# A change to a kernel

A Trainium2 kernel in raw Bass. Each change is traced through the code before it is run; then its result is given, and at the end why.

## The inputs

From the reference program:

~~~python
D_MODEL = 1024
BATCH = 1
SEQ = 512
DEPTH = 2
GRID_W = 64
CTX_LEN = 256
BRANCH_W = D_MODEL // 2
N_BRANCH = 3
M_HEADS = 4
M_DV = BRANCH_W // M_HEADS
M_DQK = M_DV // 2
M_CHUNK = 128
M_INIT = -1e30
POOL_GROUPS = 4
POOL_GC = BRANCH_W // POOL_GROUPS
POOL_WINDOWS = (2, 4, 8, 16)
NA_HEADS = 8
NA_DH = BRANCH_W // NA_HEADS
NA_KH = 8
NA_KW = 16
N_EXPERTS = 16
EXPERT_FF = D_MODEL
EC_FACTOR = 2
ROPE_BASE = 10000.0
RMS_EPS = 1e-6
N_MOD = 6
SPLIT_SIZES = (M_HEADS * M_DQK, M_HEADS * M_DQK, M_HEADS * M_DV, M_HEADS * M_DV, 4 * M_HEADS,
               POOL_GROUPS * POOL_GC, NA_HEADS * NA_DH, NA_HEADS * NA_DH, NA_HEADS * NA_DH,
               N_BRANCH * D_MODEL)
PROJ_W = sum(SPLIT_SIZES)
kernel_name = 'hybrid_mlstm_pool_natten_ecmoe_dit'
_drawn_inputs = setup_inputs
def setup_inputs(seed: int = 0) -> dict:
    key = jax.random.key(seed)
    ks = jax.random.split(key, 20)
    f32 = jnp.float32
    def nrm(k, shape, scale):
        return jax.random.normal(k, shape, f32) * scale
    D = D_MODEL
    lin = jnp.linspace(3.0, 6.0, M_HEADS, dtype=f32)
    gb_base = jnp.zeros((4, M_HEADS), f32).at[1].set(lin).at[3].set(lin)
    return {
        'x': nrm(ks[0], (BATCH, SEQ, D), 1.0),
        'c': nrm(ks[1], (BATCH, D), 1.0),
        'ctx': nrm(ks[2], (BATCH, CTX_LEN, D), 1.0),
        'c_ctx': nrm(ks[3], (D,), 1.0),
        'norm_gain': 1.0 + nrm(ks[4], (DEPTH, 4, D), 0.05),
        'ada_w': nrm(ks[5], (DEPTH, D, N_MOD * D), 0.5 * D ** -0.5),
        'ada_b': nrm(ks[6], (DEPTH, N_MOD * D), 0.02),
        'w_in': nrm(ks[7], (DEPTH, D, PROJ_W), D ** -0.5),
        'mlstm_gate_bias': gb_base[None] + nrm(ks[8], (DEPTH, 4, M_HEADS), 0.1),
        'pool_w': nrm(ks[9], (DEPTH, POOL_GROUPS, POOL_GC, POOL_GC), POOL_GC ** -0.5),
        'pool_scale': 1.0 + nrm(ks[10], (DEPTH, BRANCH_W), 0.1),
        'na_rpb': nrm(ks[11], (DEPTH, NA_HEADS, 2 * NA_KH - 1, 2 * NA_KW - 1), 0.1),
        'w_branch': nrm(ks[12], (DEPTH, N_BRANCH, BRANCH_W, D), BRANCH_W ** -0.5),
        'w_out': nrm(ks[13], (DEPTH, D, D), D ** -0.5),
        'router_w': nrm(ks[14], (DEPTH, D, N_EXPERTS), D ** -0.5),
        'w_gate': nrm(ks[15], (DEPTH, N_EXPERTS, D, EXPERT_FF), D ** -0.5),
        'w_up': nrm(ks[16], (DEPTH, N_EXPERTS, D, EXPERT_FF), D ** -0.5),
        'w_down': nrm(ks[17], (DEPTH, N_EXPERTS, EXPERT_FF, D), EXPERT_FF ** -0.5),
    }
def setup_inputs(seed=0):
    import zlib
    import numpy as np
    out = dict(_drawn_inputs(seed))
    spreads = {}
    factors = {'na_rpb': 3.789}
    for name, (base, spread) in spreads.items():
        noise = np.random.default_rng([zlib.crc32(name.encode()), seed]).standard_normal(out[name].shape)
        drawn = base * np.exp(spread * noise) if base else spread * noise
        out[name] = __import__('jax').numpy.asarray(drawn.astype(out[name].dtype))
    for name, factor in factors.items():
        out[name] = (out[name] * factor).astype(out[name].dtype)
    return out
~~~

## The kernel

This version passes the check below. Parts that the changes do not touch are left out, as marked.

~~~python
import concourse.bass as bass
from concourse import mybir
from contextlib import ExitStack
F32 = mybir.dt.float32
F32R = mybir.dt.float32r
U32 = mybir.dt.uint32
ALU = mybir.AluOpType
ACT = mybir.ActivationFunctionType
AX = mybir.AxisListType
D, S, CTX, DEPTH = 1024, 512, 256, 2
TOK = S + CTX
P = 128
KD = D // P
LT, CT = S // P, CTX // P
NT = LT + CT
# ... lines 16 to 23 left out
NE, FF = 16, 1024
# ... lines 25 to 53 left out
    half = DK // 2
# ... lines 55 to 64 left out
def build(nc, A, out):
    ctx = ExitStack()
    with ctx:
# ... lines 68 to 70 left out
        def sem(name):
            if name not in made:
                made[name] = ctx.enter_context(nc.semaphore(name))
            return made[name]
        def dram(name, shape):
            return nc.dram_tensor(name, shape, F32, kind="Internal").ap()
# ... lines 77 to 84 left out
        zone = sb("zone", ZW)
# ... lines 86 to 97 left out
        def cut(area, off, pattern=None, width=None, parts=P, **k):
            ap = area[0:parts, off:off + width]
            return ap.rearrange(pattern, **k) if pattern else ap
# ... lines 101 to 194 left out
        xn = cut(zone, 12288, "p (t d) -> p t d", 6144, t=NT)
        h2T = cut(zone, 18432, "p (k t) -> p k t", 6144, k=KD)
        junk = cut(zone, 24600, None, 1024)
        affn = cut(zone, 24600, "p (t e) -> p t e", NT * NE, t=NT)
        affT = cut(zone, 24700, None, TOK, parts=NE)
        tv = cut(zone, 25500, None, 96, parts=NE)
        ti = cut(zone, 25600, None, 96, parts=NE).bitcast(U32)
        tif = cut(zone, 25700, None, 96, parts=NE)
        gidx = cut(zone, 25800, None, NE + 2).bitcast(U32)
        icur = cut(zone, 25820, None, 1).bitcast(U32)
        twide = cut(zone, 26100, "p (x g n) -> p x g n", 512, parts=NE, x=2, g=2)
        gval = cut(zone, 25822, "p (g e) -> p g e", 2 * NE, g=2)
        sidx = cut(zone, 25854, "p (g e) -> p g e", 2 * NE, g=2).bitcast(U32)
        gcur = cut(zone, 25886, None, 2)
        iprev = cut(zone, 25888, None, 2).bitcast(U32)
        aexp = cut(zone, 25900, "p (t e) -> p t e", NT * NE, t=NT)
        asum, arec = cut(zone, 26000, None, NT), cut(zone, 26010, None, NT)
        xe = cut(zone, 18432, None, 1024)
        xeT = cut(zone, 19456, "p (k c) -> p k c", 768, k=KD)
        gsil = cut(zone, 20224, None, 768)
        hidm = cut(zone, 20992, None, 768)
# ... lines 216 to 228 stand in the diff
        def add(key, src, slot, pat, **k):
            filled[slot] += 1
            units[key] = (src, slot, filled[slot], pat, k)
        w_in, ada, wbr, wout = A["w_in"], A["ada_w"], A["w_branch"], A["w_out"]
# ... lines 233 to 235 left out
        for l in range(DEPTH):
            n = [0]
            def nxt(key, src):
                add((l,) + key, src, n[0] % 3, None)
# ... lines 240 to 250 left out
            for q in range(12):
                c = C_BG + 256 * q
                add((l, "bg", q), w_in[l][:, c:c + 256].rearrange("(k p) n -> p k n", p=P), 2 - q % 2, None)
            for j in range(2):
                add((l, "wout", j), kn512(wout[l], 512 * j), 2 - j, None)
# ... lines 256 to 258 left out
        SPLITS = [(name, half) for name in ("qk", "v", "o", "kn", "qn", "vn", "pu") for half in range(2)] \
            + [(name, q) for q in range(12) for name in ("bg", "wb")]
        NSP = len(SPLITS)
        PER = dict(half=7, h_hi=8, x_back=32, hss=1, hroot=1, m_nd=12, m_qcs=12, logit=1, aff=1, afftr=1, asub=1, aexp=1, top=1,
                   toptr=1, n3_ss=6, x_tile=6, xn_out=16, pu=4, pw_in=16, rope=4,
                   qk_tr=6, qkT=6, m_s=12, m_qc=12, m_sd=12, m_num=12,
                   m_um=12, m_D=12, m_kv=10, m_vw=10, m_C=10, mg_mm=24, mg_sg=24, mg_free=24,
                   mg_added=16, unit_done=96, br_hi=12, br_lo=12, gsil=16, hid=17, hid_T=16, hidL=16, icur=17, iprev=16, ig_free=17, xe_T=17, xeT=17, y_T=16,
                   yfm=32, ytm=17, xe_in=288, y_added=512, proj=12, proj_out=12, np=14, np_out=14, oproj=6,
# ... lines 268 to 272 left out
        def phase_end(eng, n):
            eng.drain().then_inc(sem("phase"), 1)
            eng.wait_ge(sem("phase"), 4 * n)
        NPH = 12
        def nt(l):
            return NT if l == 0 else LT
        def TW(l):
            return P * nt(l)
# ... lines 281 to 286 left out
        def near_rows(l):
            return l > 0
        SETS = [[(0, 0, 64, 2, 0), (1, 64, 32, 4, 512)], [(0, 0, 64, 2, 0)]]
# ... lines 290 to 310 left out
        def _(pe):
            mm, tr = nc.tensor.matmul, nc.tensor.transpose
            def unit(key):
                src, slot, count, _, _ = units[key]
# ... lines 315 to 347 left out
            for l in range(DEPTH):
                ph = NPH * l
                first = l == 0
                if first:
                    pe.wait_ge(sem("stage_in"), 80 * DEPTH)
# ... lines 353 to 389 left out
                def gate_sums():
# ... lines 391 to 393 left out
                    mm(b7[:, 144:192], ones[:, :], lf[:, :, 0:24], start=True, stop=True).then_inc(sem("gate_pe"), 1)
# ... lines 395 to 429 left out
                                i.then_inc(sem("half"), 1)
# ... lines 431 to 511 left out
                            i.then_inc(sem("half"), 1)
# ... lines 513 to 528 left out
                                i.then_inc(sem("half"), 1)
# ... lines 530 to 533 left out
                for half in range(2):
                    w = split_unit(l, "vn", half)
                    for t in range(NT):
# ... lines 537 to 540 left out
                        if half:
                            i.then_inc(sem("np"), 1)
                        elif t == NT - 1:
                            i.then_inc(sem("half"), 1)
# ... lines 545 to 681 left out
                def rows_of(k):
                    if near_rows(l):
                        return xe[0:ns, 512 * (k // 4) + k % 4:512 * (k // 4) + 512:4]
                    return xe[0:ns, k * P:(k + 1) * P]
                def gather_T(e, add_):
                    pe.wait_ge(sem("xe_in"), l * PER["xe_in"] + 16 * e + 16 * (1 + add_))
                    pe.sem_inc(sem("pe_turn"), 1)
# ... lines 689 to 692 left out
                def in_half(s, gi):
                    w = slot_ap(s).rearrange("p (k n) -> p k n", k=4)
                    _, c0, M, G, _ = SETS[l][gi]
                    W = D // G
                    for k in range(4 * (s % 2), 4 * (s % 2) + 4):
                        for j in range(G):
                            i = mm(bank(((2, 4), (3, 5))[s // 2][gi])[j * M:(j + 1) * M, 0:W], xeT[:, k, c0:c0 + M],
                                   w[:, k % 4, j * W:(j + 1) * W], start=(k == 0), stop=(k == KD - 1))
                    return i
                def out_half(s, gi):
                    w = slot_ap(s).rearrange("p (k n) -> p k n", k=4)
                    _, _, M, G, _ = SETS[l][gi]
                    W = D // G
                    for k in range(4 * (s % 2), 4 * (s % 2) + 4):
                        for j in range(G):
                            i = mm(bank((3, 5)[gi])[j * M:(j + 1) * M, 0:W],
# ... lines 709 to 721 stand in the diff
                            if not first:
                                i.then_inc(sem("unit_done"), 1)
                        if first:
                            i.then_inc(sem(("gate_L", "up_L")[s // 2]), 1)
# ... lines 726 to 731 stand in the diff
                    gather_T(e, 1)
                    if first:
                        pe.wait_ge(sem("hid_c"), e + 2)
                        pe.sem_inc(sem("pe_turn"), 1)
# ... lines 736 to 739 left out
                    pe.sem_inc(sem("pe_turn"), 1)
                    for s in (4, 5):
                        pe.wait_ge(w_ready(s), e * 16 + 16 * (moe_base[l][s] + 1))
                        pe.sem_inc(sem("pe_turn"), 1)
                        i = out_half(s, 0)
                        if not first:
                            i.then_inc(sem("unit_done"), 1)
                    if first:
                        pe.wait_ge(sem("hidC"), e + 1)
# ... lines 749 to 754 stand in the diff
            A_ = nc.scalar.activation
            n_link = [0]
            def link(ins):
                n_link[0] += 1
                ins.then_inc(sem("act_link"), 1)
                act.wait_ge(sem("act_link"), n_link[0])
            def split(l, h):
                _, slot, count, _, _ = units[(l,) + SPLITS[h]]
# ... lines 763 to 767 left out
            for l in range(DEPTH):
                ph = NPH * l
                first = l == 0
                def root(tag, tiles):
                    A_(ssx[:, 0:tiles], ssx[:, 0:tiles], ACT.Sqrt, bias=epsc, scale=1.0 / D).then_inc(sem(f"{tag}_ss"), 1)
                if first:
# ... lines 774 to 782 left out
                def norm_cols(tag, tiles, dst, which):
                    act.wait_ge(sem(f"{tag}_rstd"), l + 1)
                    for t in range(0, tiles, 2):
                        A_(xn[:, t, :], x_sb[:, t, :], ACT.Copy, scale=rstd[:, t:t + 1]).then_inc(sem(f"{tag}_xn"), 1)
# ... lines 787 to 798 left out
                A_(part, PS[3][:, 0:TOK], ACT.Copy).then_inc(sem("part"), 1)
# ... lines 800 to 877 left out
                A_(hss[:, 0:4 * nt(l)], hss[:, 0:4 * nt(l)], ACT.Sqrt, bias=epsc, scale=1.0 / DV).then_inc(sem("hroot"), 1)
# ... lines 879 to 890 left out
                for f in range(KB):
                    act.wait_ge(sem("np"), l * PER["np"] + g + 1)
                    A_(knT[:, f, :], PS[g % 4][:, 0:TOK], ACT.Copy).then_inc(sem("np_out"), 1)
# ... lines 894 to 897 left out
                for f in range(KB):
                    act.wait_ge(sem("np"), l * PER["np"] + g + 1)
# ... lines 900 to 908 left out
                for t in range(NT):
                    act.wait_ge(sem("np"), l * PER["np"] + g + 1)
# ... lines 911 to 916 left out
                    else:
                        A_(vctx[:, t - LT, :], bank(t), ACT.Copy).then_inc(sem("np_out"), 1)
# ... lines 919 to 941 left out
                for n, f in enumerate(POOL_ORDER):
# ... lines 943 to 946 left out
                    act.drain().then_inc(sem("pu"), 1)
# ... lines 948 to 952 left out
                def branch_hi(b, k):
                    A_(br_hi(b)[:, k, 0:TW(l)], brT[:, b, k, 0:TW(l)], ACT.Copy).then_inc(sem("br_hi"), 1)
# ... lines 955 to 960 left out
                for n in range(3 * KD):
# ... lines 962 to 970 left out
                    A_(sg[f % 2][:, 0:TW(l)], PS[(f % 2) * 2 + 1][:, 0:TW(l)], ACT.Sigmoid).then_inc(sem("mg_sg"), 1)
# ... lines 972 to 980 left out
                for t in range(nt(l) + 1):
                    if t < nt(l):
                        act.wait_ge(sem("y"), l * PER["y"] + t + 1)
                        link(A_(yjunk, PS[2 + t % 2][:, :], ACT.Square, accum_out=ss[:, t:t + 1]))
                        A_(ss[:, t:t + 1], ss[:, t:t + 1], ACT.Sqrt, bias=epsc, scale=1.0 / D).then_inc(sem("yss"), 1)
# ... lines 986 to 988 left out
                root("n2", nt(l))
                phase_end(act, ph + 10)
                norm_cols("n2", nt(l), h2T, 1)
                act.wait_ge(sem("narrow"), 2 * l + 2)
                A_(part[:, 0:TW(l)], PS[1][:, 0:TW(l)], ACT.Copy).then_inc(sem("part"), 1)
                act.wait_ge(sem("asub"), l * PER["asub"] + 1)
                A_(aexp[:, 0:nt(l)], aexp[:, 0:nt(l)], ACT.Exp).then_inc(sem("aexp"), 1)
# ... lines 996 to 998 left out
                act.drain().then_inc(sem("ytm"), 1)
                with act.Fori(0, NE) as e:
                    if first:
# ... lines 1002 to 1006 left out
                    if first:
                        act.wait_ge(sem("unit_done"), 6 * e + 2)
                        act.wait_ge(sem("hid_c"), e + 1)
                        A_(gsil[:, 512:768], bank(4)[:, 0:256], ACT.Silu).then_inc(sem("gsil_c"), 1)
# ... lines 1011 to 1017 stand in the diff
                        i = A_(ytm[:, 512:768], bank(5)[:, 0:256], ACT.Copy, scale=gcur[:, 1:2])
                    i.then_inc(sem("ytm"), 1)
# ... lines 1020 to 1026 stand in the diff
                        ada_rows(l + 1, 0, 1)
                    if t and l + 1 < DEPTH:
                        act.wait_ge(sem("x_tile"), l * PER["x_tile"] + t)
                        link(A_(junk, x_sb[:, t - 1, :], ACT.Square, accum_out=ssx[:, t - 1:t]))
                if l + 1 < DEPTH:
                    root("n1", NT)
        @block.vector
        def _(dve):
            V = nc.vector
            n_link = [0]
            def link(ins):
                n_link[0] += 1
                ins.then_inc(sem("dve_link"), 1)
                dve.wait_ge(sem("dve_link"), n_link[0])
            def ada_cols(l, g, b):
                dve.wait_ge(sem("ada_T"), 3 * l + g + 1)
                src = bank(b).rearrange("p (u q m) -> p u q m", u=4, q=4)[:, :, :, 0:2]
                link(V.tensor_tensor(modc[l][:, 16 * g:16 * g + 16, :].rearrange("p (u q) s -> p u q s", u=4), src,
                                     pcol[l][:, 48 + 16 * g:64 + 16 * g].rearrange("p (u q) -> p u q", u=4)
                                     .unsqueeze(3).to_broadcast([P, 4, 4, 2]), ALU.add))
            def in_scale(l, i):
                gcol = pcol[l][:, 16:48].rearrange("p (g k) -> p g k", g=4)
                V.tensor_copy(cS[i], modc[l][:, 24 * i:24 * i + 8, :])
                link(V.tensor_scalar(cA[i], modc[l][:, 24 * i + 8:24 * i + 16, :], 1.0, None, ALU.add))
                link(V.tensor_tensor(cA[i], cA[i], gcol[:, 2 * i, :].unsqueeze(2).to_broadcast([P, 8, 2]), ALU.mult))
# ... lines 1052 to 1063 left out
            for l in range(DEPTH):
                ph = NPH * l
                first = l == 0
                if first:
# ... lines 1068 to 1070 left out
                    dve.sem_inc(sem("pcol"), 1)
# ... lines 1072 to 1074 left out
                def norm_cols(tag, tiles, dst, which):
                    dve.wait_ge(sem(f"{tag}_ss"), l + 1)
                    link(V.reciprocal(rstd[:, 0:tiles], ssx[:, 0:tiles]))
                    dve.sem_inc(sem(f"{tag}_rstd"), 1)
# ... lines 1079 to 1081 left out
                    if tiles > LT:
                        for k in range(KD):
                            dve.wait_ge(sem(f"{tag}_T"), l * KD + k + 1)
                            V.tensor_scalar(dst[:, k, S:TOK], PS[k % 4][:, S:TOK], cA[which][:, k, 1:2],
                                            cS[which][:, k, 1:2], ALU.mult, ALU.add).then_inc(sem(f"{tag}_colC"), 1)
# ... lines 1087 to 1113 left out
                dve.drain()
# ... lines 1115 to 1125 left out
                dve.drain().then_inc(sem("gate_dve"), 1)
# ... lines 1127 to 1132 left out
                dve.drain()
# ... lines 1134 to 1136 left out
                dve.drain()
# ... lines 1138 to 1141 left out
                dve.drain().then_inc(sem("gate_dve"), 1)
                dve.wait_ge(sem("gate_pe"), gate_pe(l, "uT"))
                V.tensor_copy(uS, b7[0:64, 192:320]).then_inc(sem("gate_dve"), 1)
                for t in range(LT):
# ... lines 1146 to 1158 left out
                    V.tensor_tensor(qk_tm[:, t, :], t_rope[0], t_rope[1], ALU.add).then_inc(sem("rope"), 1)
# ... lines 1160 to 1207 left out
                dve.sem_inc(sem("hss"), 1)
                dve.wait_ge(sem("hroot"), l * PER["hroot"] + 1)
                link(V.reciprocal(hrr[:, 0:4 * nt(l)], hss[:, 0:4 * nt(l)]))
                for t in range(nt(l)):
# ... lines 1212 to 1216 left out
                    V.tensor_tensor(hfin[t % 2], hsum[:, t, :], osig[t % 2], ALU.mult).then_inc(sem("hfin"), 1)
# ... lines 1218 to 1225 left out
                def fin(grp):
                    kind, hg, b, _ = steps[grp * 2]
# ... lines 1228 to 1280 left out
                dve.drain()
                for n, gi in enumerate(POOL_ORDER):
# ... lines 1283 to 1294 left out
                    dve.drain()
# ... lines 1296 to 1307 left out
                for n in range(3 * KD):
# ... lines 1309 to 1311 left out
                    V.tensor_tensor(dst[:, 0:TW(l)], sg[f % 2][:, 0:TW(l)], PS[(f % 2) * 2][:, 0:TW(l)],
                                    ALU.mult).then_inc(sem("mg_free"), 1)
# ... lines 1314 to 1316 left out
                dve.drain().then_inc(sem("y_free"), 2)
                dve.wait_ge(sem("growS0"), l + 1)
                dve.wait_ge(sem("x_back"), l * PER["x_back"] + 16 * len(streams(l)))
                for t in range(nt(l)):
# ... lines 1321 to 1324 left out
                    V.tensor_tensor(x_sb[:, t, :], x_sb[:, t, :], ytmp[t % 2], ALU.add).then_inc(sem("y_free"), 1)
                phase_end(dve, ph + 10)
                norm_cols("n2", nt(l), h2T, 1)
                n_t = nt(l)
                dve.wait_ge(sem("logit"), l * PER["logit"] + 1)
                lg = bank(0)[:, 0:n_t * NE].rearrange("p (t e) -> p t e", t=n_t)
                link(V.tensor_reduce(asum[:, 0:n_t], lg, AX.X, ALU.max))
                V.tensor_tensor(aexp[:, 0:n_t], lg, asum[:, 0:n_t].unsqueeze(2).to_broadcast([P, n_t, NE]), ALU.subtract)\
                    .then_inc(sem("asub"), 1)
                dve.wait_ge(sem("aexp"), l * PER["aexp"] + 1)
                link(V.tensor_reduce(asum[:, 0:n_t], aexp[:, 0:n_t], AX.X, ALU.add))
                link(V.reciprocal(arec[:, 0:n_t], asum[:, 0:n_t]))
                V.tensor_tensor(affn[:, 0:n_t], aexp[:, 0:n_t], arec[:, 0:n_t].unsqueeze(2).to_broadcast([P, n_t, NE]),
                                ALU.mult).then_inc(sem("aff"), 1)
                dve.wait_ge(sem("afftr"), l * PER["afftr"] + 1)
                link(V.tensor_copy(affT[:, 0:TW(l)], PS[1][0:NE, 0:TW(l)]))
                for s, t0, cnt in streams(l):
                    rows = affT[:, t0:t0 + cnt]
                    for j in range(cnt // 64):
# ... lines 1344 to 1346 left out
                        dve.drain()
                        if j < cnt // 64 - 1:
                            link(V.match_replace(rows, tv[:, o8:o8 + 8], rows, -1.0))
                link(V.tensor_copy(tif[:, 0:nslot[l]], ti[:, 0:nslot[l]]))
                if first:
                    link(V.tensor_scalar(tif[:, 64:96], tif[:, 64:96], float(S), None, ALU.add))
                for g, (s, c0, M, G, _) in enumerate(SETS[l]):
# ... lines 1354 to 1360 stand in the diff
                ns = nslot[l]
                V.tensor_copy(gidx[0:ns, 0:NE], bank(1)[0:ns, 0:NE])
# ... lines 1363 to 1369 stand in the diff
                eA, eS = (mxA, mxS) if near_rows(l) else (cA[1], cS[1])
                def modulate(tag_e):
                    ps = PS[0][:, :].rearrange("p (k c) -> p k c", k=KD)
                    for s, c0, cw in [(0, 0, 64)] + ([(1, 64, 32)] if first else []):
                        V.tensor_tensor(xeT[:, :, c0:c0 + cw], ps[:, :, c0:c0 + cw],
                                        eA[:, :, s:s + 1].to_broadcast([P, KD, cw]), ALU.mult)
                    dve.drain()
                    for s, c0, cw in [(0, 0, 64)] + ([(1, 64, 32)] if first else []):
                        i = V.tensor_tensor(xeT[:, :, c0:c0 + cw], xeT[:, :, c0:c0 + cw],
                                            eS[:, :, s:s + 1].to_broadcast([P, KD, cw]), ALU.add)
                    i.then_inc(sem("xeT"), 1)
                dve.drain().then_inc(sem("hid"), 1)
                if first:
                    dve.drain().then_inc(sem("hid_c"), 1)
                dve.wait_ge(sem("xe_T"), l * PER["xe_T"] + 1)
                V.tensor_copy(icur[0:ns, :], gidx[0:ns, 1:2]).then_inc(sem("icur"), 1)
# ... lines 1386 to 1397 stand in the diff
                        dve.wait_ge(sem("unit_done"), l * PER["unit_done"] + 6 * e + 4)
                    dve.wait_ge(sem("gsil"), l * PER["gsil"] + e + 1)
                    V.tensor_tensor(hidm[:, 0:512], gsil[:, 0:512], bank(3), ALU.mult).then_inc(sem("hid"), 1)
                    if first:
                        dve.wait_ge(sem("unit_done"), 6 * e + 4)
                        dve.wait_ge(sem("gsil_c"), e + 1)
                        V.tensor_tensor(hidm[:, 512:768], gsil[:, 512:768], bank(5)[:, 0:256], ALU.mult)\
                            .then_inc(sem("hid_c"), 1)
                        dve.wait_ge(sem("hid_Tc"), e + 1)
                        V.tensor_copy(hidC.rearrange("p b g m -> p (b g m)"), bank(7)[:, 0:256]).then_inc(sem("hidC"), 1)
# ... lines 1408 to 1413 stand in the diff
                    dve.wait_ge(sem("n3_ss"), l * PER["n3_ss"] + t + 1)
                    link(V.reciprocal(rstd[:, t:t + 1], ss[:, t:t + 1]))
                    link(V.scalar_tensor_tensor(xn[:, t, :], xn[:, t, :], rstd[:, t:t + 1], grow[:, t // LT, :],
                                                ALU.mult, ALU.mult))
                    V.tensor_tensor(x_sb[:, t, :], x_sb[:, t, :], xn[:, t, :], ALU.add).then_inc(sem("x_tile"), 1)
        @block.gpsimd
        def _(pool):
            G = nc.gpsimd
            def split(l, h):
                slot = units[(l,) + SPLITS[h]][1]
                if h < 2:
                    pool.wait_ge(w_ready(slot), 16 * units[(l,) + SPLITS[h]][2])
                    G.tensor_copy(unit_hi(slot, ring_r), unit_lo(slot)).then_inc(sem("p_hi"), 1)
# ... lines 1427 to 1429 left out
                G.tensor_tensor(unit_lo(slot, ring_r), unit_lo(slot), unit_hi(slot, ring_r).bitcast(F32), ALU.subtract)\
                    .then_inc(sem("w_lo"), 1)
            pool.wait_ge(sem("const_in"), 16)
            for l in range(DEPTH):
                ph = NPH * l
                first = l == 0
                if not first:
# ... lines 1437 to 1452 left out
                for n in range(12):
                    st, r = n // 2, n % 2
                    c = (FW, BWD)[r][st]
                    if st < 5:
                        if n >= 2:
                            pool.wait_ge(sem("m_kv"), l * PER["m_kv"] + n - 1)
                        G.tensor_tensor(vws[n % 2], v_ext[:, c], xp1[:, r, 4 * st:4 * st + 4].unsqueeze(2)
                                        .to_broadcast([P, MH, 129]), ALU.mult).then_inc(sem("m_vw"), 1)
# ... lines 1461 to 1492 left out
                pool.dma_start(pw, A["pool_w"][l].rearrange("g p n -> p g n")).then_inc(sem("pw_in"), 16)
                split(l, 14)
                phase_end(pool, ph + 8)
                def split_branch(q):
                    pool.wait_ge(sem("w_hi"), l * (NSP - 2) + SPLITS.index(("wb", q)) - 1)
                    G.tensor_tensor(branch_w(q, False, ring_r), branch_w(q, False), branch_w(q, True, ring_r).bitcast(F32), ALU.subtract)\
                        .then_inc(sem("w_lo"), 1)
                split_branch(0)
                for n in range(3 * KD):
# ... lines 1502 to 1505 left out
                    if bi:
                        pool.wait_ge(sem("mg_free"), l * PER["mg_free"] + n + 1)
                        G.tensor_tensor(acc[:, f, 0:TW(l)], acc[:, f, 0:TW(l)], sg[f % 2][:, 0:TW(l)], ALU.add)\
                            .then_inc(sem("mg_added"), 1)
                phase_end(pool, ph + 9)
                if near_rows(l):
                    for i, src in enumerate((cA[1], cS[1])):
                        pool.dma_start(mod_dram[i].rearrange("(k p) s -> p k s", p=P), src).then_inc(sem("mod_out"), 16)
                    pool.wait_ge(sem("mod_out"), 32)
                    for i, dst in enumerate((mxA, mxS)):
# ... lines 1516 to 1518 left out
                pool.wait_ge(sem("n2_xn"), l * NT + nt(l))
                pool.dma_start(xn_dram[l][0:TW(l), :].rearrange("(t p) d -> p t d", p=P), xn[:, 0:nt(l), :])\
                    .then_inc(sem("xn_out"), 16)
# ... lines 1522 to 1550 stand in the diff
        def _(sp):
            last = [None] * 6
            def load(key):
                src, slot, count, _, _ = units[key]
                if last[slot]:
                    sp.wait_ge(sem(last[slot][0]), last[slot][1])
                nk = src.shape[1]
                dst = slot_ap(slot)[:, 0:nk * src.shape[2]]
                sp.dma_start(dst.rearrange("p (k n) -> p k n", k=nk), src).then_inc(w_ready(slot), 16)
                last[slot] = released[key]
            sp.dma_start(cst[:, :], A["tables"]).then_inc(sem("const_in"), 16)
            for l in range(DEPTH):
                rows = ((0, 8, A["c"][0].rearrange("(k p) -> k p", p=P)),
                        (8, 16, A["c_ctx"].rearrange("(k p) -> k p", p=P)),
                        (16, 48, A["norm_gain"][l].rearrange("g (k p) -> (g k) p", p=P)),
                        (48, 96, A["ada_b"][l].rearrange("(k p) -> k p", p=P)),
                        (96, 100, A["pool_scale"][l].rearrange("(k p) -> k p", p=P)))
                for r0, r1, src in rows:
                    sp.dma_start(stage[l][r0:r1, :], src).then_inc(sem("stage_in"), 16)
            for l in range(DEPTH):
                def load_tables(hg):
                    for r in range(ROWS):
                        src = A["rpb"]
                        src = bass.AP(src.tensor, src.offset + (l * NH + hg * 4) * 15 * RPW + (7 - r) * RPW,
                                      [[1, QC], [15 * RPW, 4], [1, 496]])
                        sp.dma_start(tab[r * QC:(r + 1) * QC, :, 0:496], src).then_inc(sem("tab_in"), 16)
                def load_values(grp):
                    b = grp % NB
                    if grp >= 2:
                        sp.wait_ge(sem("a_pv"), l * PER["a_pv"] + 2 * (grp - 1))
                    rows = v_dram[l].rearrange("(j c) n -> j c n", c=GW)
                    for j in range(ROWS):
                        sp.dma_start(vw[grp % 2][(j % 4) * KC:(j % 4 + 1) * KC, j // 4, :],
                                     rows[j, KSTART[b]:KSTART[b] + KC, :]).then_inc(sem(f"vw_in{grp % 2}"), 16)
                def load_branch(q):
                    src = wbr[l, q // 4, :, 256 * (q % 4):256 * (q % 4) + 256].rearrange("(k p) n -> p k n", p=P)
                    if q >= 2:
                        sp.wait_ge(sem("mg_mm"), l * PER["mg_mm"] + 2 * q - 2)
                    sp.dma_start(branch_w(q, False).rearrange("p (k n) -> p k n", k=KB), src).then_inc(sem(f"mg_in{q % 2}"), 16)
                def load_vectors():
                    sp.wait_ge(sem("pads_set"), 1)
                    sp.dma_start(gw[:, :, 0:16], w_in[l][:, C_G:C_G + 16].rearrange("(k p) n -> p k n", p=P)).then_inc(sem("gw_in"), 16)
                    sp.dma_start(rw[:, :, 0:NE], A["router_w"][l].rearrange("(k p) n -> p k n", p=P)).then_inc(sem("gw_in"), 16)
                    sp.dma_start(gbias, A["mlstm_gate_bias"][l].rearrange("(o g) h -> o (g h)", o=1).to_broadcast([P, 16]))\
# ... lines 1595 to 1597 left out
                for key in [k_ for k_ in units if k_[0] == l and k_[1] not in ("bg", "wout") and not early(k_)]:
                    load(key)
                    if key[1:] == ("ada", 0, 2):
                        sp.dma_start(x_sb[:, 0:LT, :], A["x"][0].rearrange("(t p) d -> p t d", p=P)).then_inc(sem("x_in"), 16)
                        sp.dma_start(x_sb[:, LT:NT, :], A["ctx"][0].rearrange("(t p) d -> p t d", p=P)).then_inc(sem("x_in"), 16)
# ... lines 1603 to 1609 stand in the diff
                for q in range(12):
                    released[l, "bg", q] = ("mg_mm", l * PER["mg_mm"] + 2 * q + 2)
                load((l, "bg", 0))
                for i in range(2):
                    sp.wait_ge(sem(f"v_out{i}"), 32 * l + 32)
                for grp in range(2 * NB):
                    if grp == NB:
                        sp.wait_ge(sem("a_bm"), l * PER["a_bm"] + 2 * NB)
                        load_tables(1)
                    load_values(grp)
                sp.wait_ge(sem(last[0][0]), last[0][1])
# ... lines 1621 to 1627 left out
                sp.wait_ge(sem("phase"), 4 * (NPH * l + 9))
                for s, t0, t1 in [(0, 0, LT), (1, LT, NT)][:len(streams(l))]:
                    src = (A["x"][0], A["ctx"][0])[s] if l == 0 else x_dram[l]
                    sp.dma_start(x_sb[:, t0:t1, :], src.rearrange("(t p) d -> p t d", p=P)).then_inc(sem("x_back"), 16)
                exp_src = [(A["w_gate"], 0), (A["w_gate"], 512), (A["w_up"], 0), (A["w_up"], 512),
                           (A["w_down"], 0), (A["w_down"], 512)]
                def expert_unit(e, s):
                    w, c = exp_src[s]
                    src = w[l][bass.ds(e, 1), c:c + 512, :]
                    if near_rows(l):
                        sp.dma_start(slot_ap(s), src.rearrange("o (p k) n -> p (o k n)", p=P)).then_inc(w_ready(s), 16)
                    else:
                        sp.dma_start(slot_ap(s).rearrange("p (k n) -> p k n", k=4),
                                     src.rearrange("o (k p) n -> p (o k) n", p=P)).then_inc(w_ready(s), 16)
                for s in range(6):
                    if s < 3:
                        sp.wait_ge(sem(last[s][0]), last[s][1])
# ... lines 1645 to 1650 stand in the diff
                        sp.sem_inc(sem("sp_turn"), 1)
                        s2, back = (s - 2) % 6, 1 if s < 2 else 0
                        sp.wait_ge(w_ready(s2), 16 * e + 16 * (moe_base[l][s2] + 1 - back))
                        sp.sem_inc(sem("sp_turn"), 1)
                        expert_unit(e, s)
                for s in range(6):
                    last[s] = ("unit_done", l * PER["unit_done"] + 6 * NE - 5 + s)
# ... lines 1658 to 1666 stand in the diff
                    sp.dma_start(x_dram[l + 1].rearrange("(t p) d -> p t d", p=P), x_sb[:, 0:LT, :]).then_inc(sem("x_out"), 16)
            for t in range(LT):
                sp.wait_ge(sem("x_tile"), (DEPTH - 1) * PER["x_tile"] + t + 1)
                sp.dma_start(out[0, t * P:(t + 1) * P, :], x_sb[:, t, :]).then_inc(sem("out"), 16)
            sp.wait_ge(sem("out"), 16 * LT)
_INS = ["x", "c", "ctx", "c_ctx", "norm_gain", "ada_w", "ada_b", "w_in", "mlstm_gate_bias", "pool_w", "pool_scale",
        "w_branch", "w_out", "router_w", "w_gate", "w_up", "w_down"]
def kernel(**inputs):
    import numpy as np
# ... lines 1676 to 1678 left out
    arrays = {n: np.ascontiguousarray(inputs[n]) for n in _INS}
    rpb = np.asarray(inputs["na_rpb"])
    wide = np.zeros(rpb.shape[:3] + (RPW,), rpb.dtype)
# ... lines 1682 to 1687 stand in the diff
    build(nc, args, out)
    r = run_bass_kernel_spmd(nc, [{f"in_{n}": a for n, a in arrays.items()}], core_ids=[0])
    return r.results[0]["out_0_dram"]
~~~

## The check

Each version is built for the chip and then run in the instruction-level simulator with its race detector on. The run must end, and the outputs must be finite and agree with the reference within bounds. A version can fail by a data race, a semaphore race, a deadlock, NaN or inf, wrong values, a read of memory that it has not written, or a refusal by the build. The simulator fills memory that was never written with NaN and refuses most reads of bytes that still belong to an earlier tile. The race detector takes semaphore waits and drains, with what follows from them, as order. Queue order serves between TensorE's matmuls and transposes, except in the row-tile case below; on another engine it does not order a compute instruction's write after an earlier compute instruction's read, whatever the distance. It also counts as data races, when nothing orders them, two engines on one PSUM bank and 32-partition quadrant, reads included; two matmuls from different row tiles of one tiling mode into one bank and quadrant; and two Pool instructions in which different Q7 cores both read or both write the same 16 partitions, the cores being counted from each operand's start partition. A wait on an engine's compute instruction covers its earlier compute instructions. Most reads of SBUF or PSUM bytes last written under another tensor's name are refused, padding included.

## Change 1, to the kernel above

~~~diff
--- before.py
+++ after.py
@@ -216,13 +216,17 @@
         hidL = cut(zone, 21760, "p (b g m) -> p b g m", 512, b=4, g=2)
         hidC = cut(zone, 22272, "p (b g m) -> p b g m", 256, b=2, g=4)
         ytm = cut(zone, 22528, None, 768)
+        oh = cut(zone, 23296, None, S)
+        iota = cut(zone, 28976, None, S)
+        idxf, idx1 = cut(zone, 26620, None, NE), cut(zone, 26640, None, 1)
+        HOT_BANKS = ((4, 5), (7, 6))
         PS = [ctx.enter_context(nc.psum_tensor(f"ps{i}", [P, 1024], F32)) for i in range(4)]
         def bank(j):
             return PS[j // 2][:, (j % 2) * 512:(j % 2) * 512 + 512]
         v_dram = [dram(f"v_dram{l}", (S, BW)) for l in range(DEPTH)]
         xn_dram = [dram(f"xn_dram{l}", (TOK, D)) for l in range(DEPTH)]
         x_dram = [dram(f"x_dram{l}", (S, D)) for l in range(DEPTH)]
-        moe_dram = [dram(f"moe_dram{l}", (TOK, D)) for l in range(DEPTH)]
+        moe_dram = [dram("moe_dram0", (TOK, D))]
         mod_dram = dram("mod_dram", (2, D, 2))
         u_dram = [dram(f"u_dram{l}", (64, P)) for l in range(DEPTH)]
         units, filled = {}, [0] * 6
@@ -709,13 +713,26 @@
                                    hidL[:, k % 4, k // 4, :] if gi == 0 else hidC[:, k % 2, k // 2, :],
                                    w[:, k % 4, j * W:(j + 1) * W], start=(k == 0), stop=(k == KD - 1))
                     return i
+                def place(e, t):
+                    pe.wait_ge(sem("oh_add"), 4 * e + (t + 1))
+                    pe.sem_inc(sem("pe_turn"), 1)
+                    for j in range(2):
+                        i = mm(bank(HOT_BANKS[t % 2][j]), oh[64 * j:64 * j + 64, t * P:(t + 1) * P],
+                               ytm[64 * j:64 * j + 64, 0:512], start=True, stop=True)
+                    i.then_inc(sem("oh_mm"), 1)
                 with pe.Fori(0, NE) as e:
                     pe.wait_ge(sem("xeT"), l * PER["xeT"] + e + 1)
                     for s in (0, 2):
                         if s == 2:
                             pe.wait_ge(sem("ytm"), l * PER["ytm"] + e + 1)
                             pe.sem_inc(sem("pe_turn"), 1)
+                            if not first:
+                                pe.wait_ge(sem("oh"), e + 1)
+                                pe.sem_inc(sem("pe_turn"), 1)
                         for half in range(2):
+                            if not first and s == 2:
+                                place(e, 2 * half)
+                                place(e, 2 * half + 1)
                             pe.wait_ge(w_ready(s + half), e * 16 + 16 * (moe_base[l][s + half] + 1))
                             pe.sem_inc(sem("pe_turn"), 1)
                             i = in_half(s + half, 0)
@@ -726,6 +743,9 @@
                             for half in range(2):
                                 in_half(s + half, 1).then_inc(sem("unit_done"), 1)
                     pe.wait_ge(sem("hid"), l * PER["hid"] + e + 2)
+                    if not first:
+                        pe.wait_ge(sem("oh_add"), 4 * e + 6)
+                        pe.sem_inc(sem("pe_turn"), 1)
                     for b in range(4):
                         i = tr(bank(6)[:, b * P:(b + 1) * P], hidm[:, b:512:4] if near_rows(l) else hidm[:, b * P:(b + 1) * P], ident)
                     i.then_inc(sem("hid_T"), 1)
@@ -749,6 +769,11 @@
                         pe.sem_inc(sem("pe_turn"), 1)
                         for s in (4, 5):
                             out_half(s, 1).then_inc(sem("unit_done"), 1)
+                if not first:
+                    pe.wait_ge(sem("ytm"), l * PER["ytm"] + NE + 1)
+                    pe.wait_ge(sem("oh"), NE + 1)
+                    for t in range(LT):
+                        place(NE, t)
                 phase_end(pe, ph + 12)
         @block.scalar
         def _(act):
@@ -1011,7 +1036,8 @@
                     act.wait_ge(sem("hid_T"), l * PER["hid_T"] + e + 1)
                     A_(hidL.rearrange("p b g m -> p (b g m)"), bank(6), ACT.Copy).then_inc(sem("hidL"), 1)
                     act.wait_ge(sem("iprev"), l * PER["iprev"] + e + 1)
-                    act.wait_ge(sem("ig_free"), l * PER["ig_free"] + e + 1)
+                    if first:
+                        act.wait_ge(sem("ig_free"), e + 1)
                     act.wait_ge(sem("unit_done"), l * PER["unit_done"] + 6 * e + 6)
                     i = A_(ytm[:, 0:512], bank(3), ACT.Copy, scale=gcur[:, 0:1])
                     if first:
@@ -1020,7 +1046,10 @@
                 phase_end(act, ph + 12)
                 for t in range(nt(l) + 1):
                     if t < nt(l):
-                        act.wait_ge(sem(f"moe_in{t}"), 16 * l + 16)
+                        if first:
+                            act.wait_ge(sem(f"moe_in{t}"), 16)
+                        else:
+                            act.wait_ge(sem("oh_add"), 4 * NE + t + 3)
                         link(A_(junk, xn[:, t, :], ACT.Square, accum_out=ss[:, t:t + 1]))
                         A_(ss[:, t:t + 1], ss[:, t:t + 1], ACT.Sqrt, bias=epsc, scale=1.0 / D).then_inc(sem("n3_ss"), 1)
                     if t == 3 and l + 1 < DEPTH:
@@ -1354,7 +1383,8 @@
                     wv = twide.rearrange("p x g (j m) -> p x g j m", m=M)
                     V.tensor_copy(wv[:, 0, g], tv[:, c0:c0 + M].unsqueeze(1).to_broadcast([NE, G, M]))
                     for j in range(G):
-                        i = V.tensor_scalar(wv[:, 1, g, j], tif[:, c0:c0 + M], float(G), float(j), ALU.mult, ALU.add)
+                        i = V.tensor_scalar(wv[:, 1, g, j], tif[:, c0:c0 + M], float(G) if first else 1.0, float(j) if first else 0.0,
+                                            ALU.mult, ALU.add)
                 link(i)
                 dve.sem_inc(sem("top"), 1)
                 dve.wait_ge(sem("toptr"), l * PER["toptr"] + 1)
@@ -1363,7 +1393,7 @@
                 V.tensor_copy(gidx[0:ns, NE:NE + 2], bank(1)[0:ns, 0:2])
                 for g in range(len(SETS[l])):
                     V.tensor_copy(gval[:, g, :], bank(1)[:, 16 + g * NE:16 + (g + 1) * NE])
-                    i = V.tensor_copy(sidx[:, g, :], bank(1)[:, 48 + g * NE:48 + (g + 1) * NE])
+                    i = V.tensor_copy(sidx[:, g, :] if first else idxf, bank(1)[:, 48 + g * NE:48 + (g + 1) * NE])
                 link(i)
                 link(V.tensor_copy(icur[0:ns, :], gidx[0:ns, 0:1]))
                 phase_end(dve, ph + 11)
@@ -1386,12 +1416,34 @@
                 if near_rows(l):
                     dve.wait_ge(sem("mod_in"), 32)
                 modulate(0)
+                def placed(e, t):
+                    dve.wait_ge(sem("oh_mm"), 4 * e + (t + 1))
+                    for j in range(2):
+                        i = V.tensor_tensor(xn[:, t, 512 * j:512 * j + 512], xn[:, t, 512 * j:512 * j + 512],
+                                            bank(HOT_BANKS[t % 2][j]), ALU.add)
+                    i.then_inc(sem("oh_add"), 1)
+                if not first:
+                    dve.wait_ge(sem("xn_out"), l * PER["xn_out"] + 16)
+                    V.memset(xn[:, 0:LT, :], 0.0)
+                    V.memset(ytm[:, 0:512], 0.0)
+                    V.memset(oh, 0.0)
+                    dve.drain().then_inc(sem("oh"), 1)
+                    dve.drain().then_inc(sem("oh_add"), 2)
+                    dve.wait_ge(sem("iota_in"), 16)
                 with dve.Fori(0, NE) as e:
-                    dve.wait_ge(sem("ig_free"), l * PER["ig_free"] + e + 1)
                     ng = len(SETS[l])
-                    V.tensor_copy(gcur[:, 0:ng], gval[:, 0:ng, bass.ds(e, 1)].rearrange("p g o -> p (g o)"))
-                    V.tensor_copy(iprev[:, 0:ng], sidx[:, 0:ng, bass.ds(e, 1)].rearrange("p g o -> p (g o)"))\
-                        .then_inc(sem("iprev"), 1)
+                    if first:
+                        dve.wait_ge(sem("ig_free"), e + 1)
+                        V.tensor_copy(gcur[:, 0:ng], gval[:, 0:ng, bass.ds(e, 1)].rearrange("p g o -> p (g o)"))
+                        V.tensor_copy(iprev[:, 0:ng], sidx[:, 0:ng, bass.ds(e, 1)].rearrange("p g o -> p (g o)"))\
+                            .then_inc(sem("iprev"), 1)
+                    else:
+                        dve.wait_ge(sem("ytm"), l * PER["ytm"] + e + 1)
+                        V.tensor_copy(gcur[:, 0:1], gval[:, 0, bass.ds(e, 1)]).then_inc(sem("iprev"), 1)
+                        for t in range(LT):
+                            placed(e, t)
+                        link(V.tensor_copy(idx1, idxf[:, bass.ds(e, 1)]))
+                        V.tensor_scalar(oh, iota, idx1, None, ALU.is_equal).then_inc(sem("oh"), 1)
                     if first:
                         dve.wait_ge(sem("up_L"), e + 1)
                     else:
@@ -1408,6 +1460,9 @@
                     dve.wait_ge(sem("xe_T"), l * PER["xe_T"] + e + 2)
                     V.tensor_copy(icur[0:ns, :], gidx[0:ns, bass.ds(e + 2, 1)]).then_inc(sem("icur"), 1)
                     modulate(e)
+                if not first:
+                    for t in range(LT):
+                        placed(NE, t)
                 phase_end(dve, ph + 12)
                 dve.wait_ge(sem("growS1"), l + 1)
                 for t in range(n_t):
@@ -1522,29 +1577,31 @@
                 phase_end(pool, ph + 11)
                 ns = nslot[l]
                 pool.wait_ge(sem("xn_out"), l * PER["xn_out"] + 16)
-                pool.wait_ge(sem("zero_out"), 16 * NT * (l + 1))
+                if first:
+                    pool.wait_ge(sem("zero_out"), 16 * NT)
                 def gather():
                     G.indirect_dma_start(xe[0:ns, :], None, xn_dram[l][0:TW(l), :],
                                          bass.IndirectOffsetOnAxis(ap=icur[0:ns, 0:1], axis=0)).then_inc(sem("xe_in"), 16)
                 gather()
-                pool.drain().then_inc(sem("ig_free"), 1)
+                if first:
+                    pool.drain().then_inc(sem("ig_free"), 1)
                 pool.wait_ge(sem("icur"), l * PER["icur"] + 1)
                 gather()
                 with pool.Fori(0, NE) as e:
                     pool.wait_ge(sem("icur"), l * PER["icur"] + e + 2)
                     pool.sem_inc(sem("pool_turn"), 1)
                     gather()
-                    pool.wait_ge(sem("iprev"), l * PER["iprev"] + e + 1)
-                    pool.wait_ge(sem("ytm"), l * PER["ytm"] + e + 2)
-                    pool.sem_inc(sem("pool_turn"), 1)
-                    nset = len(SETS[l])
-                    for g, (_, _, M, parts, c) in enumerate(SETS[l]):
-                        W = D // parts
-                        G.indirect_dma_start(moe_dram[l][0:TW(l), :].rearrange("t (j n) -> (t j) n", n=W),
-                                             bass.IndirectOffsetOnAxis(ap=iprev[:, g:g + 1], axis=0),
-                                             ytm[:, c:c + W], None, compute_op=ALU.add).then_inc(sem("y_added"), 16)
-                    pool.wait_ge(sem("y_added"), l * PER["y_added"] + 16 * nset * e + 16 * nset)
-                    pool.sem_inc(sem("ig_free"), 1)
+                    if first:
+                        pool.wait_ge(sem("iprev"), e + 1)
+                        pool.wait_ge(sem("ytm"), e + 2)
+                        pool.sem_inc(sem("pool_turn"), 1)
+                        for g, (_, _, M, parts, c) in enumerate(SETS[l]):
+                            W = D // parts
+                            G.indirect_dma_start(moe_dram[l][0:TW(l), :].rearrange("t (j n) -> (t j) n", n=W),
+                                                 bass.IndirectOffsetOnAxis(ap=iprev[:, g:g + 1], axis=0),
+                                                 ytm[:, c:c + W], None, compute_op=ALU.add).then_inc(sem("y_added"), 16)
+                        pool.wait_ge(sem("y_added"), 16 * len(SETS[l]) * e + 16 * len(SETS[l]))
+                        pool.sem_inc(sem("ig_free"), 1)
                 pool.wait_ge(sem("xe_in"), (l + 1) * PER["xe_in"])
                 phase_end(pool, ph + 12)
         @block.sync
@@ -1603,7 +1660,7 @@
                     if key[1:] == ("qk", 0):
                         load_vectors()
                     if key[1:] == ("vn", 0):
-                        for t in range(NT):
+                        for t in range(NT if l == 0 else 0):
                             sp.dma_start(moe_dram[l][t * P:(t + 1) * P, :], A["zeros"]).then_inc(sem("zero_out"), 16)
                         sp.wait_ge(sem("phase"), 4 * (NPH * l + 5))
                         load_tables(0)
@@ -1645,6 +1702,9 @@
                     elif s == 3:
                         sp.wait_ge(sem("phase"), 4 * (NPH * l + 9))
                     expert_unit(0, s)
+                if near_rows(l):
+                    sp.wait_ge(sem("phase"), 4 * (NPH * l + 11))
+                    sp.dma_start(iota, A["iota"]).then_inc(sem("iota_in"), 16)
                 with sp.Fori(1, NE) as e:
                     for s in range(6):
                         sp.wait_ge(sem("unit_done"), l * PER["unit_done"] + 6 * e + (s - 5))
@@ -1658,9 +1718,10 @@
                 if l + 1 < DEPTH:
                     for j in range(3):
                         load((l + 1, "ada", l + 1, j))
-                sp.wait_ge(sem("y_added"), l * PER["y_added"] + 16 * len(SETS[l]) * NE)
-                for t in range(nt(l)):
-                    sp.dma_start(xn[:, t, :], moe_dram[l][t * P:(t + 1) * P, :]).then_inc(sem(f"moe_in{t}"), 16)
+                if l == 0:
+                    sp.wait_ge(sem("y_added"), 16 * len(SETS[l]) * NE)
+                    for t in range(nt(l)):
+                        sp.dma_start(xn[:, t, :], moe_dram[l][t * P:(t + 1) * P, :]).then_inc(sem(f"moe_in{t}"), 16)
                 if l + 1 < DEPTH:
                     load((l + 1, "ada", l + 1, 3))
                     sp.wait_ge(sem("x_tile"), l * PER["x_tile"] + NT)
@@ -1682,6 +1743,7 @@
     wide[..., 16:16 + rpb.shape[3]] = rpb
     arrays["rpb"] = wide
     arrays["tables"] = constants()
+    arrays["iota"] = np.tile(np.arange(S, dtype=np.float32)[None], (P, 1))
     arrays["zeros"] = np.zeros((P, D), np.float32)
     args = {n: nc.dram_tensor(f"in_{n}", a.shape, F32, kind="ExternalInput").ap() for n, a in arrays.items()}
     out = nc.dram_tensor("out_0_dram", (1, S, D), F32, kind="ExternalOutput").ap()
~~~

### Trace

1. Hunks in order.
 - Allocation: adds `oh` (zone 23296 to 23808), `iota` (28976 to 29488), `idxf` (26620 to 26636), `idx1` (26640) and `HOT_BANKS = ((4, 5), (7, 6))`; `moe_dram` keeps layer 0 only.
 - PE: `place(e, t)` with semaphores `oh`, `oh_add`, `oh_mm`, in layer 1 only. It also adds an `oh_add` wait before the bank 6 transposes and a tail `place(NE, t)`.
 - ACT: the `ig_free` wait is kept for layer 0 only; the final norm waits on `oh_add` in layer 1.
 - DVE: the index is no longer multiplied by G; `idxf`, `placed`, memsets, loop copies of `gcur` and `idx1`, and the one-hot `tensor_scalar` are added.
 - Pool: scatter, `zero_out` and `ig_free` are layer 0 only.
 - SP: `zero_out` and `moe_in` are layer 0 only, and the `iota` load is new. Host: the `iota` array.

2. Space. `oh` starts exactly where `ytm` ends (22528 + 768 = 23296) and ends before `affn` at 24600. It overlaps `h2T`, which precedes phase 11. `idxf` starts after `twide` ends at 26612. `ZW` and anything else near 28976 stand in omitted lines, so nothing is concluded from them.

3. Arithmetic of the placement. In layer 1 `SETS` is `(0, 0, 64, 2, 0)`, so `ytm` row 64j+m holds columns 512j to 512j+511 of slot m. `wv[:, 1, 0, j]` is now the plain token number for both j, transposed into `idxf`. `oh` row r has 1.0 at that token. `place` contracts 64 rows per j into [128, 512], and `placed` adds the result to `xn[:, t, 512*j:...]`. Token and column mapping agree with the old row 2·token+j. Correct.

4. Do the two matmuls of `place` collide? j=0 uses rows 0-63 and bank 4 or 7; j=1 uses rows 64-127 and bank 5 or 6. The Trainium skill's PSUM page forbids different row tiles in one bank and quadrant at the same time; here each bank has one row tile only. The transposes into bank 6 follow `oh_add` >= 4e+6. Closed.

5. Bank reuse. `oh_add` starts at 2.
 - Trip 0: `place(0,0)` waits 1 and `place(0,1)` waits 2. `place(0,2)` waits 3, which is `placed(0,0)`; `place(0,3)` waits 4, which is `placed(0,1)`.
 - Trip 7: `place(7,0)` waits 29, and `placed(6,2)` makes 2+24+3 = 29.
 - Last: `place(16,0)` waits 65, and `placed(15,2)` makes 2+60+3 = 65.
 - The wait 4e+6 equals `placed(e,3)`, so bank 6 is read before the transposes. ACT's read of bank 6 precedes the `ytm` increment that PE waits for in the next trip.
 - ACT's final wait 4·16+t+3 = 67+t matches `placed(16,t)`. Closed.

6. `ytm` and `oh` lifetimes. Expert e's ACT write of `ytm` waits `unit_done` 6e+6, and PE's `place(e, ...)` stands before that. `oh` is rewritten after `placed(e,3)` saw `oh_mm` 4e+4. PE's wait `oh` >= e+1 takes the zeros at e=0 and expert e-1's one-hot later. `gcur` is rewritten after `ytm` e+1, when ACT has finished with the old value. `xn` is zeroed after `xn_out` and drained before `oh`. A repeated add to one tile is ordered through `oh_add`, PE and `oh_mm`. Closed.

7. Progress. `place(e,2)` needs `placed(e,0)`. DVE reaches it after `ytm` e+1 and `oh_mm` 4e+1, both already produced. `iota_in` needs phase 11 from the four compute engines, and SP issued expert 0's weights earlier. The Pool gathers depend on `icur`, whose DVE copy waits `xe_T`; the removed scatter waits did not protect `xe`. No cycle appears.

8. The one-hot construction: `link(V.tensor_copy(idx1, idxf[:, bass.ds(e, 1)]))`, then `V.tensor_scalar(oh, iota, idx1, None, ALU.is_equal)`. Operands are fp32 in SBUF with a [P,1] scalar, which is legal. Does `link` order the two on every trip?
 - `link` does `n_link[0] += 1`, increments `dve_link` and waits for the Python value `n_link[0]`.
 - The body stands under `with dve.Fori(0, NE) as e`. A `with` body runs once in Python, and `e` is a runtime value, as `bass.ds(e, 1)` shows. The wait value is therefore one constant N.
 - Trip 0: `dve_link` is N-1 before, the copy raises it to N, and the wait holds properly.
 - Trip 1: `dve_link` is already N. The copy will make N+1, but the wait asks for N and passes at once.
 - Trip 7: the value before the copy is N+6. Trip 15: N+14. Both pass at once.

9. Does something else order them from trip 1 on? Nothing stands between the copy and the `tensor_scalar` except that dead wait. The `placed` waits and `modulate`'s `dve.drain()` are before the copy or after the read. The Trainium skill's VectorE page says that the DRAIN does not make a same-engine read after write safe, and measured a [P,1] result used as the next operation's scalar as stale. That is this shape exactly. The write of `idx1` and its read are unordered in trips 1 to 15.

10. Do other printed loop parts share this? `modulate` uses `dve.drain()`, and the other printed DVE and ACT loop instructions use semaphore values with `e` in them; this is the only printed `link` in a hardware loop. After the loop `dve_link` stands 15 above `n_link`. So `link(V.reciprocal(rstd[:, t:t + 1], ss[:, t:t + 1]))` waits for a value already passed, and the following `scalar_tensor_tensor` reads `rstd` unordered. The same holds for its `xn` result and the add into `x_sb`.

11. Is it a semaphore race instead? Every increment of `dve_link` comes from DVE in order, and the loop's wait for N was already met by trip 0's increment. The count is unambiguous but no longer protects the data.

12. Weighing: banks, counts and mapping hold. The first fault met is the unordered `idx1` write and read in the second trip of layer 1's expert loop, present on every schedule. The `rstd` pair after the loop comes second. Stale values could also give wrong placement, but the detector meets the conflict first. The forecast is a data race.

Verdict before the run: it fails with a data race (chance of passing: 4 in 100).

### Result

The version failed with a data race.

~~~text
RaceCondition: Single-core race (core 0)
READ(zone) without proper synchronization with prior op WRITE(zone) which is DVE instruction #1209, but this READ is only synchronized with DVE instructions through #1204.
Prior Instruction I-12075 : DVE TensorCopy out=[dt.float32@zone_set+26640:[[29744, 128], [1, 1]]] in=[dt.float32@zone_set:R[DVE_tmp_12080][[29744, 128], [1, 1]]]  update:S[dve_link]++1
Current Instruction I-12083 : DVE TensorScalarPtr wait:S[dve_link]>=362 out=[dt.float32@zone_set+23296:[[29744, 128], [1, 512]]] in=[dt.float32@zone_set+28976:[[29744, 128], [1, 512]], dt.float32@zone_set+26640:[[29744, 128], [1, 1]]] op0=AluOpType.is_equal reverse0=False op1=AluOpType.bypass reverse1=False apply_transpose=False is_tensor_scalar_addr=False is_scalar_tensor_tensor=False is_tensor_tensor_scan=False negate_second_output=False  update:S[oh]++1
~~~

## Trying a fix

Steps 8 to 10 found this fault. DVE instruction #1209 is the copy into `idx1` at zone column 26640, and `dve_link` >= 362 is the constant wait, which covers only #1204. A drain orders every trip and leaves the later `link` counts true.

~~~diff
--- before.py
+++ after.py
@@ -1443,5 +1443,6 @@
                         for t in range(LT):
                             placed(e, t)
-                        link(V.tensor_copy(idx1, idxf[:, bass.ds(e, 1)]))
+                        V.tensor_copy(idx1, idxf[:, bass.ds(e, 1)])
+                        dve.drain()
                         V.tensor_scalar(oh, iota, idx1, None, ALU.is_equal).then_inc(sem("oh"), 1)
                     if first:
~~~

The drain stands between the copy and the `tensor_scalar` in all 16 trips, as in `modulate`. With no `link` left in the loop, `dve_link` and `n_link` agree again for the `rstd` and `xn` pairs after it. The next write of `idx1` follows the drain of `modulate(e)`. No count or space changes. The risk is a fault hidden so far, such as another user of the `iota` columns on left-out lines; bank and semaphore counts recount correctly. Chance of passing: 86 in 100.

The patched version passed the check.

The pass confirms for the check that a drain between the write and read of `idx1` suffices and that nothing hidden fails; the patched version was not run on a chip. It cures the fault and gives up nothing of the change. No run tested the later `link` pairs alone. "which covers only #1204" misreads the wait: 362 is trip 0's copy. Counted back, #1204 fits the last add of `placed(1, 1)`, covered through `oh_mm`. "No count or space changes" leaves out one count: `dve_link` no longer rises in the loop.

## Why change 1 failed

The rule comes from the check: between a write and a read on DVE only waits and drains, with what follows from them, count as order, and a wait for a value that an earlier trip reached does not cover this trip's write. Before the change the loop had no `idx1`. The index went into `iprev`, and the Pool scatter read it behind the `iprev` semaphore, whose target contains `e`. The drain is a cure, since the Trainium skill's PSUM page says that a drain waits until the engine is fully idle.

A chip would likely be harmed: the VectorE page measured a `[P,1]` statistic from `tensor_reduce`, used as the next DVE instruction's scalar with no semaphore, as stale. Here the writer is a `tensor_copy` and the use is the same; a stale read would place rows by a stale index (not run).

The trace in hindsight. Steps 8 and 9 decided it and hold: a constant wait in a hardware loop, then no other order between copy and read. Recounted: `place(7,0)` waits 29 = 2+24+3, `place(16,0)` waits 65 = 2+60+3, the last norm waits 67+t, and `dve_link` ends 15 above `n_link`. Step 1 is too wide where it says that the index is no longer multiplied by G: that holds in layer 1 only, since the code keeps `float(G) if first`.

The fault of step 10, `rstd` and `xn` read behind waits already passed, was not reported by the run; by the code it follows from the same extra increments. The patched version does not have it. Its pass settles the bank, `oh_add` and progress doubts of steps 4 to 7 for the check. Step 2 left `ZW` open; the message shows a row step of 29744, and `iota` ends at 29488.

To carry over. When a helper that waits on a count kept in Python is called inside a hardware loop, compare its constant wait with the semaphore's value in the second trip, and then check every later call of that helper after the loop.
